# A change to a kernel

A Trainium2 kernel in raw Bass. Each change is traced through the code before it is run; then its result is given, and at the end why.

## The inputs

From the reference program:

~~~python
D_MODEL = 1024
BATCH = 1
SEQ = 256
DEPTH = 2
CTX_LEN = 256
GRID_W = 64
ROPE_BASE = 10000.0
EPS = 1e-6
Q_BLOCK = 128
MLA_HEADS = 8
MLA_Q_RANK = 256
MLA_KV_RANK = 128
MLA_NOPE = 64
MLA_ROPE = 32
MLA_V = 64
MLA_QK = MLA_NOPE + MLA_ROPE
CONV_CH = 512
CONV_W = 31
GQA_HEADS = 8
GQA_KV_HEADS = 2
GQA_HD = 64
N_BRANCH = 3
IN_SIZES = (MLA_Q_RANK, MLA_KV_RANK, MLA_ROPE, 2 * CONV_CH, GQA_HEADS * GQA_HD, GQA_KV_HEADS * GQA_HD, GQA_KV_HEADS * GQA_HD, N_BRANCH * D_MODEL)
D_IN = MLA_Q_RANK + MLA_KV_RANK + MLA_ROPE + 2 * CONV_CH + GQA_HEADS * GQA_HD + 2 * GQA_KV_HEADS * GQA_HD + N_BRANCH * D_MODEL
N_EXPERTS = 16
N_GROUPS = 4
EXPERTS_PER_GROUP = N_EXPERTS // N_GROUPS
TOP_K = 2
D_EXPERT = 512
kernel_name = "hybrid_mla_conformer_gqa_moe_dit"
_drawn_inputs = setup_inputs
def setup_inputs(seed: int = 0) -> dict:
    key = jax.random.key(seed)
    ks = jax.random.split(key, 32)
    cnt = [0]
    def nrm(shape, scale):
        k = ks[cnt[0]]
        cnt[0] += 1
        return scale * jax.random.normal(k, shape, jnp.float32)
    def gain(shape):
        return 1.0 + nrm(shape, 0.02)
    L, D, E, F = DEPTH, D_MODEL, N_EXPERTS, D_EXPERT
    return {
        'x': nrm((BATCH, SEQ, D), 1.0),
        'c': nrm((BATCH, D), 1.0),
        'ctx': nrm((BATCH, CTX_LEN, D), 1.0),
        'c_ctx': nrm((D,), 1.0),
        'w_mod': nrm((L, D, 6 * D), 0.5 * D ** -0.5),
        'b_mod': nrm((L, 6 * D), 0.02),
        'norm1_g': gain((L, D)),
        'norm2_g': gain((L, D)),
        'w_in': nrm((L, D, D_IN), D ** -0.5),
        'mla_q_norm': gain((L, MLA_Q_RANK)),
        'mla_kv_norm': gain((L, MLA_KV_RANK)),
        'mla_w_uq': nrm((L, MLA_Q_RANK, MLA_HEADS * MLA_QK), MLA_Q_RANK ** -0.5),
        'mla_w_ukv': nrm((L, MLA_KV_RANK, MLA_HEADS * (MLA_NOPE + MLA_V)), MLA_KV_RANK ** -0.5),
        'mla_q_gain': gain((L, MLA_QK)),
        'mla_k_gain': gain((L, MLA_QK)),
        'mla_w_o': nrm((L, MLA_HEADS * MLA_V, D), (MLA_HEADS * MLA_V) ** -0.5),
        'conv_w': nrm((L, CONV_W, CONV_CH), CONV_W ** -0.5),
        'conv_b': nrm((L, CONV_CH), 0.02),
        'conv_ln_g': gain((L, CONV_CH)),
        'conv_ln_b': nrm((L, CONV_CH), 0.02),
        'conv_w_o': nrm((L, CONV_CH, D), CONV_CH ** -0.5),
        'gqa_q_gain': gain((L, GQA_HD)),
        'gqa_k_gain': gain((L, GQA_HD)),
        'gqa_w_o': nrm((L, GQA_HEADS * GQA_HD, D), (GQA_HEADS * GQA_HD) ** -0.5),
        'w_out': nrm((L, D, D), D ** -0.5),
        'router_w': nrm((D, E), D ** -0.5),
        'router_bias': nrm((E,), 0.01),
        'moe_w_gate': nrm((L, E, D, F), D ** -0.5),
        'moe_w_up': nrm((L, E, D, F), D ** -0.5),
        'moe_w_down': nrm((L, E, F, D), F ** -0.5),
    }
def setup_inputs(seed=0):
    import zlib
    import numpy as np
    out = dict(_drawn_inputs(seed))
    spreads = {}
    factors = {'norm1_g': 8.0,
     'mla_q_norm': 8.0,
     'mla_kv_norm': 4.573,
     'mla_q_gain': 8.0,
     'mla_k_gain': 8.0,
     'conv_b': 10.697,
     'conv_ln_g': 3.034,
     'conv_ln_b': 4.478,
     'gqa_q_gain': 8.0,
     'gqa_k_gain': 8.0}
    for name, (base, spread) in spreads.items():
        noise = np.random.default_rng([zlib.crc32(name.encode()), seed]).standard_normal(out[name].shape)
        drawn = base * np.exp(spread * noise) if base else spread * noise
        out[name] = __import__('jax').numpy.asarray(drawn.astype(out[name].dtype))
    for name, factor in factors.items():
        out[name] = (out[name] * factor).astype(out[name].dtype)
    return out
~~~

## The kernel

This version passes the check below. Parts that the changes do not touch are left out, as marked.

~~~python
from contextlib import ExitStack
import concourse.bass as bass
from concourse import mybir
P = 128
D, SEQ, CTX, DEPTH = 1024, 256, 256, 2
LT, CT = SEQ // P, CTX // P
NT = LT + CT
KC = D // P
D_MOD = 6 * D
QR, KVR, ROPE, NOPE, VD, H = 256, 128, 32, 64, 64, 8
QK = NOPE + ROPE
CC, CW = 512, 31
GH, GKV, GD = 8, 2, 64
NE, NG, EG, F = 16, 4, 4, 512
GRID_W = 64
EPS = 1e-6
HALF = 512
COL_CQ, COL_CONV, COL_GQ = 0, QR + KVR + ROPE, QR + KVR + ROPE + 2 * CC
COL_GK = COL_GQ + GH * GD
COL_GATE = COL_GK + 2 * GKV * GD
D_IN = COL_GATE + 3 * D
W_CQKV = QR + KVR + ROPE
ITEMS = 24
LISTW = ITEMS + 2
PADW = SEQ + CW - 1
ZEROED = 16 * 5
HEAD_A = GH + GKV + 1
# ... lines 28 to 30 left out
ALU = mybir.AluOpType
ACT = mybir.ActivationFunctionType
AX = mybir.AxisListType.X
C_ID, C_ROPE = 0, 128
ROPEW = 2 * (2 * 8) + 2 * (2 * 16)
C_ALL = C_ROPE + LT * ROPEW
R_S, R_MASK = 0, 1
R_TRI, R_ONES, R_TOK, R_EID, R_REV, R_GREV, R_IT, R_LT = 0, 128, 256, 260, 276, 292, 296, 304
R_ALL = R_LT + NE * NE
MODB, MODG = D_MOD // HALF, D_MOD // HALF // 4
MODSLOT = (1, 2, 3, 0)
MERGE = (2, 0)
MSLOT = (4, 5, 1, 2, 3, 0)
class Banks:
    def __init__(self, full, free):
        self.full, self.free = full, free
        self.uses = [0] * len(full)
        self.turn = {}
        self.at = {}
    def plan(self, key, banks):
        n = self.turn.get(banks, 0)
        self.turn[banks] = n + 1
        b = banks[n % len(banks)]
        self.at[key] = (b, self.uses[b])
        self.uses[b] += 1
    def wait_free(self, eng, key):
        b, k = self.at[key]
        if k:
            eng.wait_ge(self.free[b], k)
    def wait_full(self, eng, key):
        b, k = self.at[key]
        eng.wait_ge(self.full[b], k + 1)
    def wait_read(self, eng, key):
        b, k = self.at[key]
        eng.wait_ge(self.free[b], k + 1)
    def filled(self, ins, key):
        ins.then_inc(self.full[self.at[key][0]], 1)
    def read(self, ins, key):
        ins.then_inc(self.free[self.at[key][0]], 1)
def backbone(nc, a, consts, out):
    with ExitStack() as ctx:
        sem = lambda n: ctx.enter_context(nc.semaphore(n))
        ps = [ctx.enter_context(nc.psum_tensor(f"bank{i}", [P, HALF], F32)) for i in range(8)]
        base = (nc.sbuf_base + 63) // 64 * 64
        def sb(name, at, shape, dt=F32):
            return nc.alloc_sbuf_tensor_at(name, [P, *shape], dt, offset=base + 4 * at)
# ... lines 77 to 79 left out
        ypad = sb("ypad", o + 2048, [4, 2, PADW])
        cv = sb("cv", o + 2048 + 8 * PADW, [4, 2, SEQ])
        q_tm = sb("q_tm", o, [NT, H, QK])
        kfull = sb("kfull", o + 3072, [NT, H, QK])
        o += 2048 + 8 * PADW + 2048
        v_tm = sb("v_tm", o, [NT, H * VD])
        oT_mla = sb("oT_mla", o, [4, NT * P])
        o += 2048
        x_sb = sb("x_sb", o, [NT, D]); o += 4096
        hT = sb("hT", o, [KC, NT * P]); o += 4096
        rowA = sb("rowA", o, [2, D])
        rowB = sb("rowB", o + 2048, [2, D])
        merged = sb("merged", o, [NT, D]); o += 4096
# ... lines 93 to 110 left out
        rcst = sb("rcst", o - 1536, [R_ALL])
        def small(name, shape):
            nonlocal o
            t = sb(name, o, shape)
            n = 1
            for d in shape:
                n *= d
            o += (n + 7) // 8 * 8
            return t
# ... lines 120 to 123 left out
        convc = small("convc", [4, CW + 3])
# ... lines 125 to 131 left out
        ni = sb("ni", o + 24, [32], I32)
# ... lines 133 to 151 left out
        mods = sb("mods", m0 + 4 * W_CQKV + 1024, [D_MOD])
# ... lines 153 to 163 left out
        mod_d = nc.dram_tensor("mod_d", [2, DEPTH * D_MOD], F32, kind="Internal").ap()
        list_d = [nc.dram_tensor(f"list_d{l}", [P * LISTW, 1], U32, kind="Internal").ap() for l in range(DEPTH)]
        h2_d = [nc.dram_tensor(f"h2_d{l}", [(NT, LT)[l] * P, D], F32, kind="Internal").ap() for l in range(DEPTH)]
        y_d = [nc.dram_tensor(f"y_d{l}", [ITEMS * P, D], F32, kind="Internal").ap() for l in range(DEPTH)]
        ident = cst[:, C_ID:C_ID + P]
        bank = Banks([sem(f"bank_full{i}") for i in range(8)], [sem(f"bank_read{i}") for i in range(8)])
        s_cst, s_c, s_x, s_zero, s_out = sem("s_cst"), sem("s_c"), sem("s_x"), sem("s_zero"), sem("s_out")
        slab_in = [sem(f"slab_in{i}") for i in range(4)]
        mod_in = [sem(f"mod_in{i}") for i in range(4)]
        mod_full, mod_read = sem("mod_full"), sem("mod_read")
        mod_out = [sem(f"mod_out{i}") for i in range(MODG)]
        s_bias = sem("s_bias")
        s_silu_c, s_zset = sem("s_silu_c"), sem("s_zset")
        dve_step, act_step = sem("dve_step"), sem("act_step")
        names = ["pad", "sq", "sqm", "sqrt", "rows1", "rows2", "rows3", "rows4", "par", "h", "csq", "cn", "st", "nrm",
                 "nmax", "cvd", "lnv", "lns", "mg", "xm", "h2", "h2o", "rcst", "mask", "ni", "xf", "scat"]
        S = [{n: sem(f"{n}{l}") for n in names} for l in range(DEPTH)]
        mnames = ["gu", "sig", "h", "xt", "xtA", "xtD", "ht", "htA", "y", "yA", "yD", "cur"]
        M = [{n: sem(f"moe_{n}{l}") for n in mnames} for l in range(DEPTH)]
        m_in = [[sem(f"moe_in{l}_{i}") for i in range(6)] for l in range(DEPTH)]
# ... lines 184 to 186 left out
        QT = [NT, LT]
        keys_of = [(0, NT) if t < LT else (LT, NT) for t in range(NT)]
        def slabs(l):
            T = QT[l] - 1
            def win(c0, w):
                return [(w_cols(a["w_in"][l], c0, w), w)]
            def gates(b):
                for hf in range(2):
                    yield f"g{b}{hf}", win(COL_GATE + b * D + hf * HALF, HALF), (l, "g", b, hf, T)
            def branch(b):
                w = a[("mla_w_o", "conv_w_o", "gqa_w_o")[b]]
                yield f"o{b}", [(w[l].rearrange("(k p) n -> p k n", p=P), None)], (l, "o", b, 1, T)
# ... lines 199 to 211 left out
        def w_cols(w, c0, n):
            return w[:, c0:c0 + n].rearrange("(k p) n -> p k n", p=P)
# ... lines 214 to 221 left out
        def wait_slab(eng, l, name):
            slot, v = slab_at[l, name]
            eng.wait_ge(slab_in[slot], v)
            return slab[slot]
        lo, hi = (0, 1, 2, 3), (4, 5, 6, 7)
        def attn_units(l):
            return [(h, t) for h in range(H) for t in range(QT[l])]
        def plan_layer(l):
            T = QT[l]
# ... lines 231 to 292 left out
            bank.plan((l, "place"), (1,))
            if l + 1 < DEPTH:
                for j in range(MODB):
                    bank.plan((l, "mod", j), (2, 3, 6, 7))
        def par_count(l):
            return 16 * (11 if l == 0 else 10)
        def attn_order(l, kind):
            U = attn_units(l)
            yield 0, "head"
            for i in range(len(U) + 3):
                if i + 1 < len(U) and U[i + 1][1] == 0:
                    yield U[i + 1][0], "head"
                if i < len(U):
                    yield i, "s"
                if 2 <= i <= len(U) + 1:
                    yield i - 2, "pT"
                if i >= 3:
                    yield i - 3, "pv"
        for l in range(DEPTH):
            plan_layer(l)
        def load_expert(sp, l, slot, kind, w):
            src = w.rearrange("o (k p) n -> p (o k) n", p=P)
            dst = slab[slot][:] if kind < 2 else slab[slot][:].rearrange("p (k j) n -> p k (j n)", k=4)
            sp.dma_start(dst, src).then_inc(m_in[l][slot], 16)
        def store_item(sp, l, m, u, item):
            sp.wait_ge(m["yA"], item + 2)
            sp.wait_ge(m["yD"], item + 2)
            sp.dma_start(y_d[l][bass.ds(item * P, P), :], yg[:, u, :]).then_inc(m_yo[l][u], 16)
        block = ctx.enter_context(nc.Block())
        @block.sync
        def _(sp):
# ... lines 324 to 327 left out
            with sp.Fori(0, MODG) as i:
                for u in range(4):
                    sp.wait_ge(mod_read, 4 * i + (u + 1))
                    sp.dma_start(slab[u][:], w_v[:, :, bass.ds((4 * i + u) * HALF, HALF)]).then_inc(mod_in[u], 16)
            for l in range(DEPTH):
                mine = [q for q in slab_plan if q[0] == l]
                for n, (_, name, src, slot, loads, last) in enumerate(mine):
                    if n >= 4:
                        bank.wait_full(sp, mine[n - 4][5])
                    elif l and n == 1:
                        for t in range(NT):
                            sp.wait_ge(m_yk[t], 32 * l)
                    elif l == 0:
                        sp.wait_ge(mod_read, MODB + 1 + slot)
                    if name == "up":
                        flat = slab[slot][:].rearrange("p k n -> p (k n)")
                        uq = a["mla_w_uq"][l].rearrange("(k p) n -> p k n", p=P)
# ... lines 345 to 354 left out
                def load_item(u, e):
                    for kind, w in enumerate(("moe_w_gate", "moe_w_up", "moe_w_down")):
                        yield kind, MSLOT[3 * u + kind], a[w][l][e]
                slot_last = {1: mine[13][5], 2: mine[14][5], 3: mine[15][5], 0: mine[16][5], 4: mine[12][5], 5: mine[12][5]}
                for u in range(2):
                    for kind, slot, w in load_item(u, slice(u, u + 1)):
                        bank.wait_full(sp, slot_last[slot])
                        load_expert(sp, l, slot, kind, w)
                        if (u, kind) == (0, 1) and l + 1 < DEPTH:
                            w_v = a["w_mod"][l + 1].rearrange("(k p) n -> p k n", p=P)
                            for j in range(MODB):
# ... lines 366 to 368 left out
                                slot_last[at] = (l, "mod", j)
                sp.wait_ge(S[l]["ni"], 1)
                pairs = sp.value_load(ni[0:1, ITEMS:ITEMS + 1], min_val=NE // 2, max_val=ITEMS // 2)
                with sp.Fori(1, pairs) as q:
# ... lines 373 to 384 left out
        def _(pe):
            def fill(key, mms):
                bank.wait_free(pe, key)
                ins = None
                for ins in mms:
                    pass
                bank.filled(ins, key)
            def pb(key):
                return ps[bank.at[key][0]]
            pe.wait_ge(s_cst, 16)
            pe.wait_ge(s_c, 32)
            pe.transpose(ps[7][:, 0:2 * KC], crow[0:2 * KC, :], ident[0:2 * KC, 0:2 * KC]).then_inc(mod_full, 1)
            pe.wait_ge(s_silu_c, 2)
            with pe.Fori(0, MODG) as i:
                for u in range(4):
                    pe.wait_ge(mod_in[u], 16 * i + 16)
                    pe.wait_ge(mod_read, 4 * i + (u + 1))
                    for k in range(KC):
                        mm = pe.matmul(ps[u][0:2, :], sT[:, k:2 * KC:KC], slab[u][:, k, :], start=k == 0, stop=k == KC - 1)
                    mm.then_inc(mod_full, 1)
            def transposes(key, parts, rows=P):
                bank.wait_free(pe, key)
                for src, c in parts:
                    k, n = src.shape[0], src.shape[-1]
                    mm = pe.transpose(pb(key)[0:n, c:c + k], src, ident[0:k, 0:k])
                bank.filled(mm, key)
            def product(key, lhs, rhs, n, c=0, rows=P):
                bank.wait_free(pe, key)
                for k in range(len(lhs)):
                    mm = pe.matmul(pb(key)[0:rows, c:c + n], lhs[k], rhs[k], start=k == 0, stop=k == len(lhs) - 1)
                bank.filled(mm, key)
            for l in range(DEPTH):
                T, s = QT[l], S[l]
                def h_transposes(t):
                    pe.wait_ge(s["h"], t + 1)
                    for hf in range(2):
                        transposes((l, "h", t, hf), [(htile[:, t % 2, (4 * hf + c) * P:(4 * hf + c + 1) * P], c * P) for c in range(4)])
                def project(name, t, w, key=None):
                    sl = wait_slab(pe, l, name)
                    product(key or (l, name, t), [hT[:, k, t * P:(t + 1) * P] for k in range(KC)], [sl[:, k, 0:w] for k in range(KC)], w)
                for t in range(T):
                    h_transposes(t)
                    bank.wait_read(pe, (l, "h", t, 0))
                    bank.wait_read(pe, (l, "h", t, 1))
                    project("b1", t, CC)
                for t in range(T):
                    project("b2", t, CC)
                for t in range(T, NT):
                    h_transposes(t)
# ... lines 434 to 452 left out
                for c in range(3):
                    tiles = range(T) if c < 2 else range(NT)
                    transposes((l, "cT", c), [(cqkv[:, t, c * P:(c + 1) * P], t * P) for t in tiles])
                pe.wait_ge(s["cvd"], 4)
                for t in range(T):
                    r = (t % LT) * P
# ... lines 459 to 477 left out
                def branch(b, hf, t):
                    oT = (oT_mla, zT, oT_gqa)[b]
                    wo = wait_slab(pe, l, f"o{b}")[:].rearrange("p (k j) n -> p k (j n)", k=4)
                    product((l, "o", b, hf, t), [oT[:, c, t * P:(t + 1) * P] for c in range(4)],
                            [wo[:, c, hf * HALF:(hf + 1) * HALF] for c in range(4)], HALF)
# ... lines 483 to 487 left out
                U = attn_units(l)
# ... lines 489 to 535 left out
                def h2_transposes(t):
                    pe.wait_ge(s["h2"], t + 1)
                    for hf in range(2):
                        transposes((l, "h2", t, hf), [(htile[:, t % 2, (4 * hf + c) * P:(4 * hf + c + 1) * P], c * P) for c in range(4)])
# ... lines 540 to 546 left out
                def modulation(js):
                    for j in js if l + 1 < DEPTH else ():
                        at = MODSLOT[j % 4]
                        pe.wait_ge(mod_in[at], 16 * (MODG + j // 4 + 1))
                        product((l, "mod", j), [sT[:, k:2 * KC:KC] for k in range(KC)], [slab[at][:, k, :] for k in range(KC)], HALF, rows=2)
# ... lines 552 to 580 left out
                def gather_T(item, u):
                    pe.wait_ge(m_xg[l][u], item)
                    for hf, X in enumerate((X0, X1)):
                        for c in range(4):
                            mm = pe.transpose(X[:, c * P:(c + 1) * P], xg[:, u, (4 * hf + c) * P:(4 * hf + c + 1) * P], ident)
                        mm.then_inc(m["xt"], 1)
# ... lines 587 to 623 left out
        def _(act):
            steps = [0]
            def step(ins):
                ins.then_inc(act_step, 1)
                steps[0] += 1
                act.wait_ge(act_step, steps[0])
            def copy_of(key, dst, src):
                bank.wait_full(act, key)
                bank.read(act.activation(dst, src, ACT.Copy), key)
            def pb(key):
                return ps[bank.at[key][0]]
            act.wait_ge(mod_full, 1)
            act.activation(csig[:], ps[7][:, 0:2 * KC], ACT.Sigmoid).then_inc(s_silu_c, 1)
            act.wait_ge(mod_full, 4)
            act.dma_start(x_sb[:, 0:LT, :], a["x"].rearrange("o (t p) d -> p (o t) d", p=P)).then_inc(s_x, 16)
            act.dma_start(x_sb[:, LT:NT, :], a["ctx"].rearrange("o (t p) d -> p (o t) d", p=P)).then_inc(s_x, 16)
            def modulation_out(l, g):
                w = D_MOD // MODG
                act.dma_start(mod_d[:, l * D_MOD + g * w:l * D_MOD + (g + 1) * w], mods[0:2, g * w:(g + 1) * w]).then_inc(mod_out[g], 16)
            for l in range(DEPTH):
                T, s, m = QT[l], S[l], M[l]
                def square(n, t):
                    if n:
                        act.wait_ge(s["sq"], n)
                    act.activation(junk[:], x_sb[:, t, :], ACT.Square, accum_out=ssum[:, 0, t:t + 1]).then_inc(s["sq"], 1)
                def root(n, t):
                    act.wait_ge(s["sqm"], n + 1)
                    act.activation(ssum[:, 2, t:t + 1], ssum[:, 1, t:t + 1], ACT.Sqrt).then_inc(s["sqrt"], 1)
                def h_copies(name, t):
                    for hf in range(2):
                        key = (l, name, t, hf)
                        copy_of(key, hT[:, 4 * hf:4 * hf + 4, t * P:(t + 1) * P], pb(key)[:].rearrange("p (c n) -> p c n", c=4))
                def conv_input_gates():
                    for t in range(T):
                        key = (l, "b2", t)
                        bank.wait_full(act, key)
                        if t >= 2:
                            bank.wait_read(act, (l, "b1", t - 2))
                        bank.read(act.activation(sgt[:, t % 2, :], pb(key)[:], ACT.Sigmoid), key)
                if l == 0:
                    act.wait_ge(s_x, 32)
                    for t in range(NT):
                        square(t, t)
                    for g in range(MODG):
                        act.wait_ge(mod_read, 4 * (g + 1) + 4)
                        modulation_out(l, g)
                    for t in range(NT):
                        root(t, t)
                    for t in range(T):
                        h_copies("h", t)
                    conv_input_gates()
                    for g in range(MODG):
                        act.wait_ge(mod_out[g], 16)
                else:
# ... lines 678 to 708 left out
                def conv_gate(hf):
                    for t in range(T):
                        key = (l, "g", 1, hf, t)
                        bank.wait_full(act, key)
                        bank.read(act.activation(merged[:, t, hf * HALF:(hf + 1) * HALF], pb(key)[:], ACT.Sigmoid), key)
# ... lines 714 to 741 left out
                act.activation(stat[:, :, HEAD_A:35], stat[:, :, HEAD_A:35], ACT.Sqrt).then_inc(s["st"], 1)
                U = attn_units(l)
                for kind in ("gqa", "mla"):
                    d = QK if kind == "mla" else GD
                    kslot = (lambda h: h % 2) if kind == "mla" else (lambda h: h // 4)
                    scale = float(d) ** -0.5
                    for i, stage in attn_order(l, kind):
                        key = (l, kind, stage, i)
                        if stage == "head":
                            if kind == "mla" or i % 4 == 0:
                                key = (l, kind, "kT", i)
                                copy_of(key, headT[0:d, kslot(i), 1, :], pb(key)[0:d, :])
                            continue
                        h, t = U[i]
                        n = keys_of[t][1] - keys_of[t][0]
                        if stage == "s":
                            act.wait_ge(s["nmax"], (len(U) if kind == "mla" else 0) + i + 1)
                            bank.wait_full(act, key)
                            if i >= 2:
# ... lines 761 to 787 left out
                def h2_store(t):
                    if t not in stored:
                        stored.append(t)
                        act.wait_ge(s["h2"], t + 1)
                        act.dma_start(h2_d[l][t * P:(t + 1) * P, :], htile[:, t % 2, :]).then_inc(s["h2o"], 16)
# ... lines 793 to 822 left out
                with act.Fori(0, pairs) as q:
                    for u in range(2):
                        done = 2 * q + (u + 1)
                        act.wait_ge(m["gu"], 4 * q + (2 * u + 1))
                        act.wait_ge(m["h"], done)
                        act.activation(sg[:, u, :], ps[2][:], ACT.Silu).then_inc(m["sig"], 1)
                        act.wait_ge(m["xt"], 4 * q + (2 * u + 3))
                        act.activation(xgT[:, 1 - u, 0:4, :], X0[:].rearrange("p (c n) -> p c n", c=4), ACT.Copy).then_inc(m["xtA"], 1)
# ... lines 831 to 840 left out
        def _(dve):
            steps = [0]
            def step(ins):
                ins.then_inc(dve_step, 1)
                steps[0] += 1
                dve.wait_ge(dve_step, steps[0])
            def pb(key):
                return ps[bank.at[key][0]]
            TT, TS, STT, RED = dve.tensor_tensor, dve.tensor_scalar, dve.scalar_tensor_tensor, dve.tensor_reduce
            dve.sem_inc(mod_read, 4)
            dve.memset(zero[:], 0).then_inc(s_zset, 1)
            dve.wait_ge(s_silu_c, 1)
            TT(sT[:], ps[7][:, 0:2 * KC], csig[:], ALU.mult).then_inc(s_silu_c, 1)
            def mean(l, n, t):
                dve.wait_ge(S[l]["sq"], n + 1)
                TS(ssum[:, 1, t:t + 1], ssum[:, 0, t:t + 1], 1.0 / D, EPS, ALU.mult, ALU.add).then_inc(S[l]["sqm"], 1)
            dve.wait_ge(s_bias, 16)
            with dve.Fori(0, MODG) as i:
                for u in range(4):
                    dve.wait_ge(mod_full, 4 * i + (u + 2))
                    cols = mods[0:2, bass.ds((4 * i + u) * HALF, HALF)]
                    TT(cols, ps[u][0:2, :], cols, ALU.add).then_inc(mod_read, 1)
            for l in range(DEPTH):
                T, s, m = QT[l], S[l], M[l]
                def scales(k, rows, n_rows, n):
                    dve.wait_ge(S[k][rows], n_rows)
                    for r in range(n):
                        ins = STT(out=rowA[:, r, :], in0=rowA[:, r, :], scalar=1.0, in1=normg[:], op0=ALU.add, op1=ALU.mult)
                    step(ins)
                def normalise(k, n, t, free, done):
                    dve.wait_ge(S[k]["sqrt"], n + 1)
                    step(dve.reciprocal(ssum[:, 2, t:t + 1], ssum[:, 2, t:t + 1]))
                    free(k, t)
                    step(STT(out=htile[:, t % 2, :], in0=x_sb[:, t, :], scalar=ssum[:, 2, t:t + 1], in1=rowA[:, t // LT, :],
                             op0=ALU.mult, op1=ALU.mult))
                    TT(htile[:, t % 2, :], htile[:, t % 2, :], rowB[:, t // LT, :], ALU.add).then_inc(S[k][done], 1)
                def free1(k, t):
                    if t >= 2:
                        bank.wait_full(dve, (k, "h", t - 2, 1))
                if l == 0:
                    for t in range(NT):
                        mean(0, t, t)
                    scales(0, "rows1", 16 * 5, 2)
                    for t in range(NT):
                        normalise(0, t, t, free1, "h")
                    for g in range(MODG):
                        dve.wait_ge(mod_out[g], 16)
                for t in range(T):
                    key = (l, "b1", t)
                    bank.wait_read(dve, (l, "b2", t))
                    bank.wait_full(dve, key)
# ... lines 892 to 897 left out
                def cn():
                    dve.wait_ge(s["csq"], 2)
                    TS(cstat[:, :, 0:1], cstat[:, :, 0:1], 1.0 / QR, EPS, ALU.mult, ALU.add)
                    TS(cstat[:, :, 1:2], cstat[:, :, 1:2], 1.0 / KVR, EPS, ALU.mult, ALU.add).then_inc(s["csq"], 1)
                    dve.wait_ge(s["csq"], 4)
                    step(dve.reciprocal(cstat[:], cstat[:]))
                    for t in range(NT):
                        if t < T:
                            TS(cqkv[:, t, 0:QR], cqkv[:, t, 0:QR], cstat[:, t, 0:1], None, ALU.mult)
                        ins = TS(cqkv[:, t, QR:QR + KVR], cqkv[:, t, QR:QR + KVR], cstat[:, t, 1:2], None, ALU.mult)
                    ins.then_inc(s["cn"], 1)
                ns = T // LT
                for pair in ((0, 1), (2, 3)):
                    tap = {}
                    for w in range(CW):
                        for c in pair:
                            src = ypad[:, c, 0:ns, w:w + SEQ]
                            acc = cv[:, c, 0:ns, :]
                            if w == 0:
                                bank.wait_read(dve, (l, "yT", c))
                                ins = TS(acc, src, convc[:, c, 0:1], convc[:, c, CW:CW + 1], ALU.mult, ALU.add)
                            else:
                                dve.wait_ge(dve_step, tap[c])
                                ins = STT(out=acc, in0=src, scalar=convc[:, c, w:w + 1], in1=acc, op0=ALU.mult, op1=ALU.add)
                            if w < CW - 1:
                                ins.then_inc(dve_step, 1)
                                steps[0] += 1
                                tap[c] = steps[0]
                            else:
                                ins.then_inc(s["cvd"], 1)
                    if pair[0] == 0:
                        cn()
                for t in range(T):
                    bank.wait_full(dve, (l, "cvb", t))
# ... lines 932 to 935 left out
                step(ins)
                TS(mv[:, 0:T, 1:2], mv[:, 0:T, 1:2], EPS, None, ALU.add).then_inc(s["lnv"], 1)
                dve.wait_ge(s["lns"], 1)
                step(dve.reciprocal(mv[:, 0:T, 1:2], mv[:, 0:T, 1:2]))
# ... lines 940 to 942 left out
                def heads(x, d):
                    return x.rearrange("p (h d) -> p h d", d=d)
                def parts_a(t):
                    parts = [(heads(gkv[:, t, 0:GKV * GD], GD), 8, 10, 2 * QK + GD, GD, heads(gkv[:, t, 0:GKV * GD], GD), 16, 32),
                             (heads(cqkv[:, t, QR + KVR:W_CQKV], ROPE), 10, 11, QK + NOPE, ROPE, heads(kpe[:, t, :], ROPE), 8, 0)]
                    if t < T:
                        parts += [(heads(gq[:, t, :], GD), 0, 8, 2 * QK, GD, heads(gq[:, t, :], GD), 16, 32)]
                    return parts
                def parts_b(t):
                    parts = [(kfull[:, t, :, 0:NOPE], 19, 27, QK, NOPE, kfull[:, t, :, 0:NOPE], 0, 0)]
                    if t < T:
                        parts += [(q_tm[:, t, :, 0:NOPE], 11, 19, 0, NOPE, q_tm[:, t, :, 0:NOPE], 0, 0),
                                  (q_tm[:, t, :, NOPE:QK], 27, 35, NOPE, ROPE, q_tm[:, t, :, NOPE:QK], 8, 0)]
                    return parts
# ... lines 957 to 1003 left out
                def conv_branch(hf):
                    for t in range(T):
                        key = (l, "o", 1, hf, t)
                        bank.wait_read(dve, (l, "g", 1, hf, t))
                        bank.wait_full(dve, key)
                        dst = merged[:, t, hf * HALF:(hf + 1) * HALF]
                        bank.read(TT(dst, pb(key)[:], dst, ALU.mult), key)
# ... lines 1011 to 1031 left out
                U = attn_units(l)
# ... lines 1033 to 1071 left out
                def free2(k, t):
                    if t >= 2:
                        bank.wait_full(dve, (k, "h2", t - 2, 1))
                        dve.wait_ge(s["h2o"], 32)
# ... lines 1076 to 1093 left out
                def modulation(js):
                    if l + 1 < DEPTH:
                        for j in js:
                            key = (l, "mod", j)
                            bank.wait_full(dve, key)
                            cols = mods[0:2, j * HALF:(j + 1) * HALF]
                            bank.read(TT(cols, pb(key)[0:2, :], cols, ALU.add), key)
# ... lines 1101 to 1106 left out
                W = T * NE
                def r(n_=1):
                    k = slots[0]
                    slots[0] += n_
                    return r1[:, k:k + n_, :].rearrange("p k n -> p (k n)")
                def te(x, k=T):
                    return x[:, 0:k * NE].rearrange("p (t e) -> p t e", e=NE)
                def bc(x, n_, w_):
                    return x[:, 0:n_].unsqueeze(2).to_broadcast([P, n_, w_])
# ... lines 1116 to 1130 left out
                def first_largest(out_, x, n_, w_, rev):
                    v = lambda y: y[:, 0:n_ * w_].rearrange("p (n w) -> p n w", w=w_)
                    step(RED(k1[:, 0:n_], v(x), AX, ALU.max))
                    step(TT(v(k2), v(x), bc(k1, n_, w_), ALU.is_equal))
                    step(TT(v(k2), v(k2), rcst[:, rev:rev + w_].unsqueeze(1).to_broadcast([P, n_, w_]), ALU.mult))
                    step(RED(k1[:, 0:n_], v(k2), AX, ALU.max))
                    step(TT(v(out_), v(k2), bc(k1, n_, w_), ALU.is_equal))
                first_largest(gm, gs, T, NG, R_GREV)
                pen = a1
                BIG = 1e30
# ... lines 1141 to 1158 left out
                def picked(row, table):
                    for k in range(2):
                        ins = TT(p4[:, k], oh4[:, k], table, ALU.mult)
                    step(ins)
                    for k in range(2):
                        ins = RED(res[:, row * 8 + k * T:row * 8 + (k + 1) * T], p4[:, k], AX, ALU.add)
                    step(ins)
                    return res[:, row * 8:row * 8 + 2 * T]
# ... lines 1167 to 1182 left out
                big = r(4)
                b3 = big[:, 0:NE * NE].rearrange("p (e f) -> p e f", f=NE)
                ob, incl = cnt[:, 2 * NE:3 * NE], cnt[:, 3 * NE:4 * NE]
                step(TT(b3, rcst[:, R_LT:R_LT + NE * NE].rearrange("p (e f) -> p e f", f=NE), over.unsqueeze(1).to_broadcast([P, NE, NE]), ALU.mult))
                step(RED(ob, b3, AX, ALU.add))
                step(TT(incl, ob, over, ALU.add))
                V = incl[:, NE - 1:NE]
                fl = r()
                npair = fl[:, 0:1]
                step(TS(npair, V, 1.0, float(NE // 2), ALU.is_ge, ALU.add))
                for x in (3.0, 5.0, 7.0):
                    step(STT(out=npair, in0=V, scalar=x, in1=npair, op0=ALU.is_ge, op1=ALU.add))
                i3 = big[:, 0:8 * NE].rearrange("p (e f) -> p e f", f=NE)
                step(TT(i3, incl.unsqueeze(1).to_broadcast([P, 8, NE]), rcst[:, R_IT:R_IT + 8].unsqueeze(2).to_broadcast([P, 8, NE]), ALU.is_le))
                step(RED(fl[:, 8:16], i3, AX, ALU.add))
                TS(ni[:, NE:ITEMS], fl[:, 8:16], float(NE - 1), None, ALU.min)
                dve.tensor_copy(ni[:, 0:NE], rcst[:, R_EID:R_EID + NE])
                TS(ni[:, ITEMS + 2:ITEMS + 3], npair, 4.0, -2.0, ALU.mult, ALU.add)
                TS(ni[:, ITEMS + 3:ITEMS + 4], npair, 4.0, 2.0, ALU.mult, ALU.add)
                TS(ni[:, ITEMS + 1:ITEMS + 2], npair, 16.0, 16.0, ALU.mult, ALU.add)
                dve.tensor_copy(ni[:, ITEMS:ITEMS + 1], npair).then_inc(s["ni"], 1)
                p_ = picked(1, te(pos))
                e_ = picked(2, rcst[:, R_EID:R_EID + NE].unsqueeze(1).to_broadcast([P, T, NE]))
                b_ = picked(3, ob.unsqueeze(1).to_broadcast([P, T, NE]))
                gt, j_, it, sl = (res[:, 8 * k:8 * k + 2 * T] for k in (4, 5, 6, 7))
                step(TS(gt, p_, float(P), None, ALU.is_ge))
                step(STT(out=j_, in0=p_, scalar=float(2 * P), in1=gt, op0=ALU.is_ge, op1=ALU.add))
# ... lines 1210 to 1214 left out
                step(STT(out=sl, in0=j_, scalar=-float(P), in1=p_, op0=ALU.mult, op1=ALU.add))
                for k in range(2):
                    cols = slice(k * T, (k + 1) * T)
                    STT(out=rowY[:, k, 0:T], in0=it[:, cols], scalar=float(P), in1=sl[:, cols], op0=ALU.mult, op1=ALU.add)
                    ins = STT(out=rowL[:, k, 0:T], in0=sl[:, cols], scalar=float(LISTW), in1=it[:, cols], op0=ALU.mult, op1=ALU.add)
                ins.then_inc(s["mask"], 1)
                modulation(range(4, MODB))
                if l + 1 < DEPTH:
                    for g in range(MODG):
                        dve.wait_ge(mod_out[g], 32)
                UP, X1, Y1 = ps[3], ps[5], ps[0]
                for name in ("h", "yD"):
                    dve.sem_inc(m[name], 1)
                pairs = dve.value_load(ni[0:1, ITEMS:ITEMS + 1], min_val=NE // 2, max_val=ITEMS // 2)
                dve.wait_ge(m["xt"], 2)
                dve.tensor_copy(xgT[:, 0, 4:8, :], X1[:].rearrange("p (c n) -> p c n", c=4)).then_inc(m["xtD"], 1)
                with dve.Fori(0, pairs) as q:
                    for u in range(2):
                        done = 2 * q + (u + 1)
                        dve.wait_ge(m["gu"], 4 * q + (2 * u + 2))
# ... lines 1235 to 1255 left out
        def _(pool):
            def spread(dst, row, done):
                pool.dma_start(dst, row.to_broadcast([dst.shape[0], row.shape[-1]])).then_inc(done, 16)
            def mod_row(l, which, r):
                return mod_d[r:r + 1, l * D_MOD + which * D:l * D_MOD + (which + 1) * D]
            def parameters(l):
                par = S[l]["par"]
                pool.dma_start(crows[0:CW, :], a["conv_w"][l]).then_inc(par, 16)
                for k, name in enumerate(("conv_b", "conv_ln_g", "conv_ln_b")):
                    pool.dma_start(crows[CW + k:CW + k + 1, :], a[name][l:l + 1, :]).then_inc(par, 16)
                spread(qkg[:, 0:QK], a["mla_q_gain"][l:l + 1, :], par)
                spread(qkg[:, QK:2 * QK], a["mla_k_gain"][l:l + 1, :], par)
# ... lines 1268 to 1274 left out
            def rows1(l):
                spread(normg[:], a["norm1_g"][l:l + 1, :], S[l]["rows1"])
                pool.wait_ge(mod_out[0], 16 * (l + 1))
                for r in range(2):
                    spread(rowA[:, r, :], mod_row(l, 1, r), S[l]["rows1"])
                    spread(rowB[:, r, :], mod_row(l, 0, r), S[l]["rows1"])
            spread(mods[0:2, :], a["b_mod"][0:1, :], s_bias)
            parameters(0)
            pool.dma_start(rw[:], a["router_w"].rearrange("(k p) e -> p k e", p=P)).then_inc(s_zero, 16)
            pool.memset(ypad[:], 0.0).then_inc(S[0]["pad"], 1)
            rows1(0)
            pool.wait_ge(s_zset, 1)
            for l in range(DEPTH):
                pool.dma_start(list_d[l].rearrange("(p w) o -> p (w o)", p=P), zero[:]).then_inc(s_zero, 16)
            for l in range(DEPTH):
                T, s, m = QT[l], S[l], M[l]
                n = T // LT
                if l == 0:
                    pool.wait_ge(s["nrm"], 2)
                    pool.memset(normg[:], 0.0).then_inc(s_zset, 1)
                    pool.wait_ge(s_zset, 2)
                    for k in range(DEPTH):
                        rows = y_d[k][NE * P:ITEMS * P, :].rearrange("(i p) d -> p i d", p=P)
                        pool.dma_start(rows, normg[:].unsqueeze(1).to_broadcast([P, ITEMS - NE, D])).then_inc(s_zero, 16)
                bank.wait_full(pool, (l, "mla", "oT", 3))
                for g in range(1, MODG):
# ... lines 1301 to 1309 left out
                pool.wait_ge(s["xm"], 2 * T)
                pool.dma_start(rcst[:], consts[:, C_ALL:C_ALL + R_ALL]).then_inc(s["rcst"], 16)
                if l + 1 < DEPTH:
                    spread(mods[0:2, :], a["b_mod"][l + 1:l + 2, :], s_bias)
# ... lines 1314 to 1316 left out
                for t in range(T):
                    for k in range(2):
                        pool.indirect_dma_start(list_d[l], bass.IndirectOffsetOnAxis(ap=rowL[:, k, t:t + 1], axis=0), toku[:, t:t + 1], None).then_inc(s["scat"], 16)
                pool.wait_ge(s["scat"], 32 * T)
                pool.wait_ge(s["h2o"], 16 * T)
# ... lines 1322 to 1326 left out
                def gather(u):
                    pool.indirect_dma_start(xg[:, u, :], None, h2_d[l], bass.IndirectOffsetOnAxis(ap=cur[:, u, 0:1], axis=0)).then_inc(m_xg[l][u], 16)
                def take(u, col):
                    return pool.tensor_copy(cur[:, u, 0:1], lst[:, col])
# ... lines 1331 to 1368 left out
_INS = ["x", "c", "ctx", "c_ctx", "w_mod", "b_mod", "norm1_g", "norm2_g", "w_in", "mla_q_norm", "mla_kv_norm", "mla_w_uq",
# ... lines 1370 to 1396 left out
def kernel(**inputs):
# ... lines 1398 to 1402 left out
    for name in _INS:
        v = _np.ascontiguousarray(inputs[name])
        arrays[f"in_{name}"] = v
        aps[name] = nc.dram_tensor(f"in_{name}", v.shape, mybir.dt.from_np(v.dtype), kind="ExternalInput").ap()
    v = constants()
    arrays["constants"] = v
    consts = nc.dram_tensor("constants", v.shape, F32, kind="ExternalInput").ap()
    out = nc.dram_tensor("out", (1, SEQ, D), F32, kind="ExternalOutput").ap()
# ... lines 1411 to 1413 left out
~~~

## The check

Each version is built for the chip and then run in the instruction-level simulator with its race detector on. The run must end, and the outputs must be finite and agree with the reference within bounds. A version can fail by a data race, a semaphore race, a deadlock, NaN or inf, wrong values, a read of memory that it has not written, or a refusal by the build. The simulator fills memory that was never written with NaN and refuses most reads of bytes that still belong to an earlier tile.

## Change 1, to the kernel above

~~~diff
--- before.py
+++ after.py
@@ -83,6 +83,7 @@
         kfull = sb("kfull", o + 3072, [NT, H, QK])
         o += 2048 + 8 * PADW + 2048
         v_tm = sb("v_tm", o, [NT, H * VD])
+        tap = sb("tap", o, [2, 2, SEQ])
         oT_mla = sb("oT_mla", o, [4, NT * P])
         o += 2048
         x_sb = sb("x_sb", o, [NT, D]); o += 4096
@@ -174,7 +175,7 @@
         mod_out = [sem(f"mod_out{i}") for i in range(MODG)]
         s_bias = sem("s_bias")
         s_silu_c, s_zset = sem("s_silu_c"), sem("s_zset")
-        dve_step, act_step = sem("dve_step"), sem("act_step")
+        dve_step, act_step, pool_step = sem("dve_step"), sem("act_step"), sem("pool_step")
         names = ["pad", "sq", "sqm", "sqrt", "rows1", "rows2", "rows3", "rows4", "par", "h", "csq", "cn", "st", "nrm",
                  "nmax", "cvd", "lnv", "lns", "mg", "xm", "h2", "h2o", "rcst", "mask", "ni", "xf", "scat"]
         S = [{n: sem(f"{n}{l}") for n in names} for l in range(DEPTH)]
@@ -296,16 +297,18 @@
                     bank.plan((l, "mod", j), (2, 3, 6, 7))
         def par_count(l):
             return 16 * (11 if l == 0 else 10)
-        def attn_order(l, kind):
+        def attn_order(l, kind, scores_last=False):
             U = attn_units(l)
             yield 0, "head"
             for i in range(len(U) + 3):
                 if i + 1 < len(U) and U[i + 1][1] == 0:
                     yield U[i + 1][0], "head"
-                if i < len(U):
+                if i < len(U) and not scores_last:
                     yield i, "s"
                 if 2 <= i <= len(U) + 1:
                     yield i - 2, "pT"
+                if i < len(U) and scores_last:
+                    yield i, "s"
                 if i >= 3:
                     yield i - 3, "pv"
         for l in range(DEPTH):
@@ -334,8 +337,8 @@
                 for n, (_, name, src, slot, loads, last) in enumerate(mine):
                     if n >= 4:
                         bank.wait_full(sp, mine[n - 4][5])
-                    elif l and n == 1:
-                        for t in range(NT):
+                    elif l and n < 2:
+                        for t in range(1) if n == 0 else range(1, NT):
                             sp.wait_ge(m_yk[t], 32 * l)
                     elif l == 0:
                         sp.wait_ge(mod_read, MODB + 1 + slot)
@@ -424,6 +427,8 @@
                     product(key or (l, name, t), [hT[:, k, t * P:(t + 1) * P] for k in range(KC)], [sl[:, k, 0:w] for k in range(KC)], w)
                 for t in range(T):
                     h_transposes(t)
+                    if l == 0 and t == 0:
+                        pe.wait_ge(mod_read, 4 + MODB)
                     bank.wait_read(pe, (l, "h", t, 0))
                     bank.wait_read(pe, (l, "h", t, 1))
                     project("b1", t, CC)
@@ -665,10 +670,11 @@
                     for t in range(NT):
                         square(t, t)
                     for g in range(MODG):
+                        if g == MODG - 1:
+                            for t in range(NT):
+                                root(t, t)
                         act.wait_ge(mod_read, 4 * (g + 1) + 4)
                         modulation_out(l, g)
-                    for t in range(NT):
-                        root(t, t)
                     for t in range(T):
                         h_copies("h", t)
                     conv_input_gates()
@@ -745,7 +751,7 @@
                     d = QK if kind == "mla" else GD
                     kslot = (lambda h: h % 2) if kind == "mla" else (lambda h: h // 4)
                     scale = float(d) ** -0.5
-                    for i, stage in attn_order(l, kind):
+                    for i, stage in attn_order(l, kind, scores_last=True):
                         key = (l, kind, stage, i)
                         if stage == "head":
                             if kind == "mla" or i % 4 == 0:
@@ -855,7 +861,7 @@
                 dve.wait_ge(S[l]["sq"], n + 1)
                 TS(ssum[:, 1, t:t + 1], ssum[:, 0, t:t + 1], 1.0 / D, EPS, ALU.mult, ALU.add).then_inc(S[l]["sqm"], 1)
             dve.wait_ge(s_bias, 16)
-            with dve.Fori(0, MODG) as i:
+            with dve.Fori(0, MODG - 1) as i:
                 for u in range(4):
                     dve.wait_ge(mod_full, 4 * i + (u + 2))
                     cols = mods[0:2, bass.ds((4 * i + u) * HALF, HALF)]
@@ -882,6 +888,11 @@
                         mean(0, t, t)
                     scales(0, "rows1", 16 * 5, 2)
                     for t in range(NT):
+                        if t == 2:
+                            for u in range(4):
+                                dve.wait_ge(mod_full, MODB - 4 + u + 2)
+                                cols = mods[0:2, (MODB - 4 + u) * HALF:(MODB - 3 + u) * HALF]
+                                TT(cols, ps[u][0:2, :], cols, ALU.add).then_inc(mod_read, 1)
                         normalise(0, t, t, free1, "h")
                     for g in range(MODG):
                         dve.wait_ge(mod_out[g], 16)
@@ -907,8 +918,8 @@
                         ins = TS(cqkv[:, t, QR:QR + KVR], cqkv[:, t, QR:QR + KVR], cstat[:, t, 1:2], None, ALU.mult)
                     ins.then_inc(s["cn"], 1)
                 ns = T // LT
-                for pair in ((0, 1), (2, 3)):
-                    tap = {}
+                for pair in ((0, 1), (2,)):
+                    summed = {}
                     for w in range(CW):
                         for c in pair:
                             src = ypad[:, c, 0:ns, w:w + SEQ]
@@ -917,12 +928,12 @@
                                 bank.wait_read(dve, (l, "yT", c))
                                 ins = TS(acc, src, convc[:, c, 0:1], convc[:, c, CW:CW + 1], ALU.mult, ALU.add)
                             else:
-                                dve.wait_ge(dve_step, tap[c])
+                                dve.wait_ge(dve_step, summed[c])
                                 ins = STT(out=acc, in0=src, scalar=convc[:, c, w:w + 1], in1=acc, op0=ALU.mult, op1=ALU.add)
                             if w < CW - 1:
                                 ins.then_inc(dve_step, 1)
                                 steps[0] += 1
-                                tap[c] = steps[0]
+                                summed[c] = steps[0]
                             else:
                                 ins.then_inc(s["cvd"], 1)
                     if pair[0] == 0:
@@ -1186,21 +1197,6 @@
                 step(TT(b3, rcst[:, R_LT:R_LT + NE * NE].rearrange("p (e f) -> p e f", f=NE), over.unsqueeze(1).to_broadcast([P, NE, NE]), ALU.mult))
                 step(RED(ob, b3, AX, ALU.add))
                 step(TT(incl, ob, over, ALU.add))
-                V = incl[:, NE - 1:NE]
-                fl = r()
-                npair = fl[:, 0:1]
-                step(TS(npair, V, 1.0, float(NE // 2), ALU.is_ge, ALU.add))
-                for x in (3.0, 5.0, 7.0):
-                    step(STT(out=npair, in0=V, scalar=x, in1=npair, op0=ALU.is_ge, op1=ALU.add))
-                i3 = big[:, 0:8 * NE].rearrange("p (e f) -> p e f", f=NE)
-                step(TT(i3, incl.unsqueeze(1).to_broadcast([P, 8, NE]), rcst[:, R_IT:R_IT + 8].unsqueeze(2).to_broadcast([P, 8, NE]), ALU.is_le))
-                step(RED(fl[:, 8:16], i3, AX, ALU.add))
-                TS(ni[:, NE:ITEMS], fl[:, 8:16], float(NE - 1), None, ALU.min)
-                dve.tensor_copy(ni[:, 0:NE], rcst[:, R_EID:R_EID + NE])
-                TS(ni[:, ITEMS + 2:ITEMS + 3], npair, 4.0, -2.0, ALU.mult, ALU.add)
-                TS(ni[:, ITEMS + 3:ITEMS + 4], npair, 4.0, 2.0, ALU.mult, ALU.add)
-                TS(ni[:, ITEMS + 1:ITEMS + 2], npair, 16.0, 16.0, ALU.mult, ALU.add)
-                dve.tensor_copy(ni[:, ITEMS:ITEMS + 1], npair).then_inc(s["ni"], 1)
                 p_ = picked(1, te(pos))
                 e_ = picked(2, rcst[:, R_EID:R_EID + NE].unsqueeze(1).to_broadcast([P, T, NE]))
                 b_ = picked(3, ob.unsqueeze(1).to_broadcast([P, T, NE]))
@@ -1218,6 +1214,21 @@
                     STT(out=rowY[:, k, 0:T], in0=it[:, cols], scalar=float(P), in1=sl[:, cols], op0=ALU.mult, op1=ALU.add)
                     ins = STT(out=rowL[:, k, 0:T], in0=sl[:, cols], scalar=float(LISTW), in1=it[:, cols], op0=ALU.mult, op1=ALU.add)
                 ins.then_inc(s["mask"], 1)
+                V = incl[:, NE - 1:NE]
+                fl = r()
+                npair = fl[:, 0:1]
+                step(TS(npair, V, 1.0, float(NE // 2), ALU.is_ge, ALU.add))
+                for x in (3.0, 5.0, 7.0):
+                    step(STT(out=npair, in0=V, scalar=x, in1=npair, op0=ALU.is_ge, op1=ALU.add))
+                i3 = big[:, 0:8 * NE].rearrange("p (e f) -> p e f", f=NE)
+                step(TT(i3, incl.unsqueeze(1).to_broadcast([P, 8, NE]), rcst[:, R_IT:R_IT + 8].unsqueeze(2).to_broadcast([P, 8, NE]), ALU.is_le))
+                step(RED(fl[:, 8:16], i3, AX, ALU.add))
+                TS(ni[:, NE:ITEMS], fl[:, 8:16], float(NE - 1), None, ALU.min)
+                dve.tensor_copy(ni[:, 0:NE], rcst[:, R_EID:R_EID + NE])
+                TS(ni[:, ITEMS + 2:ITEMS + 3], npair, 4.0, -2.0, ALU.mult, ALU.add)
+                TS(ni[:, ITEMS + 3:ITEMS + 4], npair, 4.0, 2.0, ALU.mult, ALU.add)
+                TS(ni[:, ITEMS + 1:ITEMS + 2], npair, 16.0, 16.0, ALU.mult, ALU.add)
+                dve.tensor_copy(ni[:, ITEMS:ITEMS + 1], npair).then_inc(s["ni"], 1)
                 modulation(range(4, MODB))
                 if l + 1 < DEPTH:
                     for g in range(MODG):
@@ -1289,6 +1300,15 @@
             for l in range(DEPTH):
                 T, s, m = QT[l], S[l], M[l]
                 n = T // LT
+                bank.wait_read(pool, (l, "conv_cols"))
+                bank.wait_read(pool, (l, "yT", 3))
+                acc = cv[:, 3, 0:n, :]
+                pool.tensor_scalar(acc, ypad[:, 3, 0:n, 0:SEQ], convc[:, 3, 0:1], convc[:, 3, CW:CW + 1], ALU.mult, ALU.add).then_inc(pool_step, 1)
+                for w in range(1, CW):
+                    term = tap[:, w % 2, 0:n, :]
+                    pool.tensor_scalar(term, ypad[:, 3, 0:n, w:w + SEQ], convc[:, 3, w:w + 1], None, ALU.mult).then_inc(pool_step, 1)
+                    pool.wait_ge(pool_step, l * 2 * (CW - 1) + 2 * w)
+                    pool.tensor_tensor(acc, acc, term, ALU.add).then_inc(pool_step if w < CW - 1 else s["cvd"], 1)
                 if l == 0:
                     pool.wait_ge(s["nrm"], 2)
                     pool.memset(normg[:], 0.0).then_inc(s_zset, 1)
~~~

### Trace

1. The hunks in diff order:
 - `tap`, [2,2,256] fp32, is laid at the offset of `v_tm` and `oT_mla`.
 - Semaphore `pool_step` is added.
 - `attn_order` gains `scores_last`.
 - SP splits the `m_yk` waits over n=0 and n=1.
 - PE waits `mod_read` ≥ 4+MODB after the first `h_transposes`.
 - ACT does its roots before the last `modulation_out`.
 - ACT takes pT before s.
 - DVE's `mod_read` loop runs MODG-1 trips, and the last four adds move inside the normalise loop at t==2.
 - DVE convolves channels 0, 1 and 2, with its dict renamed `summed`.
 - The `ni` block moves after `mask`.
 - Pool convolves channel 3.

2. `tap`: 1024 words on the 2048 words of `v_tm`/`oT_mla`, so there is no growth. Can `v_tm` be written while Pool still uses `tap`? `v_tm` comes from the up-projection, which needs the `cT` transposes. PE issues those, then `pe.wait_ge(s["cvd"], 4)`, and any product using the cT copies comes later. Pool's last add is one of those four increments. In layer 1, Pool first waits for the read of `yT` 3, which follows all of layer 0's `oT_mla` products on PE. The overlap is ordered both ways.

3. `pool_step`, layer 0: the first tensor_scalar gives 1. At w=1 the term gives 2, the wait is 2, and the add gives 3. At w=2 the term gives 4 and the wait is 4. At w=30 there are 1+30+29 = 60 increments and the wait is 60; the last add goes to `cvd`. Layer 1 starts from 60 = 1·2·30, so the waits match. Each wait needs every increment issued so far, so no other increment can meet it.

4. Is slot w%2 overwritten while an add reads it? Term w is issued after the wait 2(w-1), which includes add w-2, the previous reader. Across layers, layer 0's last add (slot 0) is covered by `cvd` → PE → layer 1 `yT`. The accumulator is read by add w after add w-1, which the wait 2w counts. This Pool-to-Pool chain has semaphores, as the Trainium skill's GPSIMD page asks when another core wrote the data; here each core also stays on its own partitions.

5. Pool's inputs: `ypad` channel 3 comes with the `yT` 3 read, and `convc` with the `conv_cols` read. The planning and copies of these keys are left out (plan_layer, DVE or ACT lines). Pool touches SBUF only. The ypad borders come from Pool's own memset before its `pad` increment; whether the yT copies wait on `pad` is among the lines left out. `0:n` is 2, then 1, which fits [2,2,SEQ].

6. `cvd`: DVE gives three (c=0,1,2) and Pool one. The printed wait is for 4, so all are needed. With `(2,)`, each tap waits on `summed[2]`, the previous tap, so the chain holds; `cn()` still follows the first pair.

7. Could Pool now block others? It waits for yT 3 before its `nrm` wait and its later row loads. What precedes yT in layer 0 (parameters, pad memset, `rows1(0)`) was issued earlier, and in layer 1 it belongs to layer 0's body. The later row loads sat behind `mla oT`, well past the conv. No cycle.

8. Startup counts, MODB=12, MODG=3. DVE begins with 4; two trips give 12. PE's third trip waits `mod_read` 9..12: met. SP's third trip: the same. PE's `mod_full` reaches 1+12 = 13; DVE's late waits are 12-4+u+2 = 10..13, and product j=8+u stands at j+2 = 10+u. Columns (8+u)·512 up to (9+u)·512 are right.

9. Is there a cycle? ACT does g=0 (needs 8) and g=1 (needs 12), then the roots, which need `sqm`; DVE's means need only the squares. `rows1` needs `mod_out[0]`, already issued. Normalise 0 and 1 need the roots, which now come before ACT's wait for 16. Then DVE adds four, giving 16; ACT does g=2 and the h copies. SP's first slab loads wait 13..16, met at the same point. PE's `b1` follows. Normalise 2 waits for h 0 full, and PE transposes h 0 before its own wait for 16. Everything moves.

10. Do PE's h transposes of tile 0 hit ps[0..3] before DVE reads the last products there? The new PE wait stands after `h_transposes(0)`. If "h" is planned in `hi` (4..7) it is clean; if in `lo`, the products would be overwritten. The plan is left out (plan_layer). The wait sits exactly before `project("b1", ...)`, which fits b1 in `lo` and h in `hi`, but no printed line closes this.

11. `mods` during the late adds: DMAs g=0 and g=1 read columns below 4096, the adds write 4096..6143, and g=2 is issued after 16. DVE's `mod_out` waits remain. Disjoint.

12. SP: layer 1, n=0 waits `m_yk[0]`, n=1 waits 1..3. Earlier n=1 waited on all, so this is only stronger. The y gathers rest on stores SP issued before; their own waits are left out.

13. ACT order: at trip i, PE issues s(i), pT(i-2), pv(i-3). pT(i-2) needs the exponential of unit i-2, which ACT did at trip i-2. s(i) needs a bank that ACT freed at an earlier trip. Taking pT(i-2) first therefore waits on nothing later on ACT. The tail trips yield the same stages. No deadlock shows.

14. `ni` after `mask`: does a value it needs get overwritten? `ob` and `incl` lie in `cnt`; `picked` writes `p4` and `res`; `big` is rewritten by `i3` before its reduce; `fl` is a fresh slot. Names: nothing printed between uses `V`, `npair` or `fl`. The values hold.

15. A second question: DVE now reads `rcst` and its scratch after `mask`, while Pool may start scattering. If Pool then gathers into bytes aliased with `rcst` or `r1` after `mask` alone, that is a race. Its scatter reads `rowL` and `toku`; before the gathers come `scat`, `h2o` and lines left out. SP waits `ni` before its items in the loop. No printed line shows an overlap, so this stays open but without evidence.

16. Weighing: counts, orders and operands all close on the printed lines. The riskiest new access is Pool's use of `tap` over `v_tm`, closed by `pe.wait_ge(s["cvd"], 4)`. Remaining risk is a data race from the unseen bank plan (step 10) or scratch aliasing (step 15). The forecast is a pass.

Verdict before the run: it passes the check (chance of passing: 73 in 100).

### Result

The version failed with a data race.

~~~text
RaceCondition: Single-core race (core 0)
READ(ni_98) without proper synchronization with prior op WRITE(ni_98) which is DVE instruction #1340, but this READ is only synchronized with DVE instructions through #1334.
Prior Instruction I-8450 : DVE TensorCopy out=[dt.int32@ni_98_set+24:[[32, 128], [1, 1]]] in=[dt.float32@r1_113_set+1664:[[2048, 128], [1, 1]]]  update:S[ni1]++1
Current Instruction I-8454 : DVE TensorLoad out=[R[DVE_tmp_load_ni_98_8453]] in=[dt.int32@ni_98_set+24:[[32, 1], [1, 1]]] 
~~~

## Trying a fix

The message names DVE's own TensorCopy #1340, `dve.tensor_copy(ni[:, ITEMS:ITEMS + 1], npair).then_inc(s["ni"], 1)`, and the later DVE load of the same word by `pairs = dve.value_load(...)`; `ni1` is layer 1. The load is synchronized only through #1334. Six writes of `ni` follow the last `step`, the reduce into `fl[:, 8:16]`, so 1340 - 6 = 1334. Before the change, the steps of `picked` and after came later than the copy and covered it. The hunk that moves the block below `mask` removed that cover. In layer 1 `modulation` and the `mod_out` waits are skipped by `l + 1 < DEPTH`. A repair has to make DVE wait for the copy. A wait on `s["ni"]` just before the load does so, keeps the moved block and serves both layers; SP's printed load already has that wait.

~~~diff
--- before.py
+++ after.py
@@ -1237,4 +1237,5 @@
                 for name in ("h", "yD"):
                     dve.sem_inc(m[name], 1)
+                dve.wait_ge(s["ni"], 1)
                 pairs = dve.value_load(ni[0:1, ITEMS:ITEMS + 1], min_val=NE // 2, max_val=ITEMS // 2)
                 dve.wait_ge(m["xt"], 2)
~~~

The wait counts the increment attached to the copy that the load reads. DVE has already issued that copy, so no cycle arises, and each layer has its own `ni` semaphore. No space or increment is added. The race surfaced in layer 1, so layer 0 had likely exercised the tap buffer, the startup order and the expert loop cleanly. Left-out aliases of `r1` or `rcst` in layer 1, and final values, remain the smaller risk. Chance of passing: 88 in 100.

The patched version passed the check.

The run confirms that the wait closes the race and that the change then passes the check; the patched version was not run on a chip, and no run tested a hunk alone. The patch cures the fault and gives up no part of the change. The same wait right after the `ni` block would also mend it, but would hold layer 0's `modulation(range(4, MODB))` adds behind the copy.

## Why change 1 failed

The deciding rule comes from the message and from the Trainium skill's VectorE page: program order on one engine does not make a read after a write safe. Before the change, the waits from the `picked` calls down to `step(STT(out=sl, ...))` stood between the `ni` copy and the load. On a chip the load could return what the word held before the copy, such as layer 0's pair count if nothing else has written there, and DVE could then run the wrong number of trips (not run).

The trace in hindsight. Step 14 is where it went wrong. It asked of the moved block only whether "a value it needs get overwritten" and which names it uses, and closed with "The values hold." It never listed the waits between the block's last write and its readers. Step 15 named the `ni` wait on SP ("SP waits `ni` before its items") but skipped the load on the Vector engine itself, where queue order alone does not suffice. Step 16 is false for the same reason: "counts, orders and operands all close on the printed lines" does not hold, and it ranked the risk in the `tap` overlap, the bank plan and the scratch instead. In layer 0 the `mod_out` wait for 32 likely hid the gap, since ACT stores the later adds' results.

The counts in steps 3 and 8 recount correctly. Step 12 is right that the SP waits are "only stronger": n=0 gains a wait, and n=1 comes after it on SP, so n=1 still follows the waits on all four tiles.

To carry over. When a block is moved later on one engine, find the waits that used to stand between its last write and each reader, that engine's own `value_load` included, and run the new gap for the last layer, where guarded waits drop out.
